# A change to a kernel

A Trainium2 kernel in raw Bass. Each change is traced through the code before it is run; then its result is given, and at the end why.

## The inputs

From the reference program:

~~~python
D_MODEL = 1024
BATCH = 1
SEQ = 512
DEPTH = 2
N_HEADS = 16
N_KV_HEADS = 2
HEAD_DIM = 64
GROUP = N_HEADS // N_KV_HEADS
ROT_DIM = HEAD_DIM // 4
ROPE_THETA = 500000.0
WINDOW = 128
BLOCK = 128
CONV_CH = D_MODEL // 2
CONV_WIDTH = 31
D_FF = -(-(8 * D_MODEL) // (3 * 256)) * 256
EPS = 1e-6
Q_W = N_HEADS * HEAD_DIM
KV_W = N_KV_HEADS * HEAD_DIM
IN_W = Q_W + 2 * KV_W + 2 * CONV_CH + 2 * D_MODEL
SPLITS = tuple(int(s) for s in np.cumsum([Q_W, KV_W, KV_W, CONV_CH, CONV_CH, D_MODEL])[:])
DEPTH_2 = 1
EXPAND = 2
D_MIX = EXPAND * D_MODEL
D_SSD = D_MIX // 2
D_SB = D_MIX - D_SSD
N_SSD_HEADS = D_SSD // HEAD_DIM
N_SB_HEADS = D_SB // HEAD_DIM
SSD_GROUPS = 2
SSD_STATE = 128
CONV_WIDTH_2 = 4
D_CONV = D_SSD + 2 * SSD_GROUPS * SSD_STATE
SSD_CHUNK = 128
SB_BLOCK = 128
D_FF_2 = -(-8 * D_MODEL // (3 * 256)) * 256
N_MOD = 6
IN_SPLITS = [int(s) for s in np.cumsum([D_SSD, D_CONV, N_SSD_HEADS, D_SB, D_SB])]
D_IN_PROJ = IN_SPLITS[-1] + D_SB
def setup_inputs(seed=0):
    out = dict(first_inputs(seed))
    for name, value in second_inputs(seed + 1).items():
        if name != "x":
            out[name + "_2"] = value
    return out
def setup_inputs(seed=0):
    import zlib
    import numpy as np
    out = dict(_drawn_inputs(seed))
    spreads = {}
    factors = {'norm_mix': 4.391,
     'q_norm': 8.0,
     'k_norm': 8.0,
     'sinks': 8.0,
     'conv_b': 2.93,
     'conv_ln_g': 5.027,
     'conv_ln_b': 5.571,
     'norm_ffn': 2.827,
     'b_ada_2': 5.878,
     'norm1_w_2': 8.0,
     'conv_b_2': 64.0,
     'd_skip_2': 200.0,
     'ssd_norm_w_2': 173.07,
     'q_norm_w_2': 80.627,
     'k_norm_w_2': 86.918,
     'norm2_w_2': 22.727}
    for name, (base, spread) in spreads.items():
        noise = np.random.default_rng([zlib.crc32(name.encode()), seed]).standard_normal(out[name].shape)
        drawn = base * np.exp(spread * noise) if base else spread * noise
        out[name] = __import__('jax').numpy.asarray(drawn.astype(out[name].dtype))
    for name, factor in factors.items():
        out[name] = (out[name] * factor).astype(out[name].dtype)
    return out
~~~

## The kernel

This version passes the check below. Parts that the changes do not touch are left out, as marked.

~~~python
import concourse.bass as bass
from concourse import mybir
from contextlib import ExitStack
F32, F32R, BF16, I32 = mybir.dt.float32, mybir.dt.float32r, mybir.dt.bfloat16, mybir.dt.int32
ACT, ALU = mybir.ActivationFunctionType, mybir.AluOpType
AX = mybir.AxisListType
P, T, D = 128, 512, 1024
KT = D // P
BLK = T // P
DEPTH = 2
HD, NH = 64, 16
FT = 22
# ... lines 13 to 22 left out
    at, out = 0, {}
# ... lines 24 to 27 left out
LAYER_PARAMS, LAYER_COLS = columns([("norm_mix", KT), ("norm_ffn", KT), ("qk_gain", 9), ("sink", NH),
# ... lines 29 to 34 left out
CONSTS, N_CONSTS = columns([("ident", P), ("ones", P), ("halves", 64), ("later", P), ("keep", P), ("swap", P),
                            ("cos", T), ("sin", T)])
def build(nc, x_t, stream, ada, params, consts, masks, spreads, out_t):
    ctx = ExitStack()
    with ctx:
# ... lines 40 to 50 left out
        tmp = sb("tmp", [P, 6, T])
# ... lines 52 to 55 left out
        rstd_q, rstd_k = root[0:NH, :], rstd[0:NH, :]
# ... lines 57 to 61 left out
        neg_sink = sb("neg_sink", [P, NH])
# ... lines 63 to 66 left out
        with ExitStack() as region:
# ... lines 68 to 72 left out
            v_t, v = sb("v_t", [P, T], F32, region), sb("v", [P, BLK, P], F32, region)
            glu = sb("glu", [P, CT, T + TAPS - 1], F32, region)
            conv = sb("conv", [P, CT, T], F32, region)
            q_floor, k_root, k_rstd = (sb(n, [P, w], F32, region) for n, w in (("q_floor", BLK), ("k_root", 2 * BLK), ("k_rstd", 2 * BLK)))
            q_root, q_scale, q_minus = (sb(n, [P, BLK * NH], F32, region) for n in ("q_root", "q_scale", "q_minus"))
# ... lines 78 to 86 left out
        with ExitStack() as region:
            xc = sb("xc", [P, XT, T], F32, region)
            xg = sb("xg", [P, BLK, D], F32, region)
# ... lines 90 to 92 left out
            with ExitStack() as before_heads:
                bn = sb("bn", [P, 2, BLK, P], F32, before_heads)
# ... lines 95 to 97 left out
                to_end, whole = sb("to_end", [P, BLK, NH], F32, before_heads), sb("whole", [P, BLK, NH], F32, before_heads)
            sb("under_v2", [P, BLK, D], F32, region)
            acs_t = sb("acs_t", [P, T], F32, region)
            dt_acs = sb("dt_acs", [P, 2, BLK, NH], F32, region)
        with ExitStack() as region:
            sh_ = sb("ssd_h", [P, KT, T], F32R, region)
            with ExitStack() as early:
                spread2 = sb("spread2", [NH, 8, P], F32, early)
            sp1 = sb("sp1", [P, 2048], F32, region)
            sl_ = sb("ssd_l", [P, KT, T], F32R, region)
            q2, k2 = sb("q2", [P, KT, T], F32, region), sb("k2", [P, KT, T], F32, region)
            v2 = sb("v2", [P, BLK, D], F32, region)
            ls1 = sb("ls1", [P, 1280], F32, region)
# ... lines 111 to 122 stand in the diff
        hi_ready, lo_ready = stage("hi_ready"), stage("lo_ready")
        used = stage("used")
        eps_ready = stage("eps_ready")
        consts_ready = stage("consts_ready")
        sq_ready, sq_used = stage("sq_ready"), stage("sq_used")
        root_ready, rstd_ready = stage("root_ready"), stage("rstd_ready")
        hh_ready, hl_ready = stage("hh_ready"), stage("hl_ready")
        x_new = stage("x_new")
        lin_free = stage("lin_free")
# ... lines 132 to 154 left out
        logit_ready, abs_ready, log_exp, log1p_ready, soft_ready, cum_ready, weight_ready, o_ready, oh_ready, ol_ready = (
            stage(n) for n in ("logit_ready", "abs_ready", "log_exp", "log1p_ready", "soft_ready", "cum_ready", "weight_ready", "o_ready", "oh_ready", "ol_ready"))
# ... lines 157 to 164 left out
        suffix_ready = stage("suffix_ready")
# ... lines 166 to 178 left out
        minus_later, keep = cst_of("later"), cst_of("keep")
        minus_ones = swap
# ... lines 181 to 193 left out
        SSD_FIRST, SSD_STEP = 2, 6
        TAPS_U, TAPS_Q = [0, 0, 4, 5, 5, 5], [5, 3, 3, 6, 6, 6, 6, 6]
        LN_TMP = [0, 1, 4, 5]
        PAIRS = NH // 2
        def ssd_tile_after(t, i):
            n = SSD_FIRST * KT + SSD_STEP * t + i + 1
            return n // KT - 1 if n % KT == 0 else None
        v_tmp = [root, rstd]
        within = [[tmp[:, 2, :], tmp[:, 3, :]], [cos, sin]]
# ... lines 203 to 208 left out
        def _(sp):
            sp.dma_start(par[:, :], params).then_inc(params_in, 16)
            sp.dma_start(raw[:, 0, :], stream[0]).then_inc(raw_in[0], 16)
            first = CONSTS["keep"][0]
            sp.dma_start(cst[:, 0:first], consts[:, 0:first]).then_inc(consts_in, 16)
            sp.dma_start(raw[:, 1, :], stream[1]).then_inc(raw_in[1], 16)
            sp.dma_start(cst[:, first:], consts[:, first:]).then_inc(tables_in, 16)
# ... lines 216 to 229 left out
        def _(pool):
# ... lines 231 to 246 left out
            def tap(l, j):
# ... lines 248 to 255 left out
                if j == TAPS - 1:
                    pool.wait_ge(pool_linked, added)
                    nc.gpsimd.tensor_scalar(acc, acc, 0.5, par_l(l, "conv_b"), ALU.mult, ALU.add).then_inc(pool_conv, 1)
# ... lines 259 to 274 left out
        def _(act):
            links = [0]
            def link(instruction):
                links[0] += 1
                instruction.then_inc(act_linked, 1)
                act.wait_ge(act_linked, links[0])
# ... lines 281 to 291 left out
            def square(item, src):
                if item >= 2:
                    act.wait_ge(sq_used, item - 1)
                af(tmp[:, item % 2, :], src, ACT.Square).then_inc(sq_ready, 1)
            def root_of(item, dst, src, mean):
                act.wait_ge(sq_used, item)
                af(dst, src, ACT.Sqrt, bias=eps[0:src.shape[0], :], scale=mean).then_inc(root_ready, 1)
            def root_of_sum(n):
                act.wait_ge(sum_ready, n)
                if n <= N1:
                    af(root[:, :], bank[:, 4, :], ACT.Sqrt, bias=eps[:, :], scale=1.0 / D).then_inc(root_ready, 1)
                else:
                    af(rms[:, :], bank[:, 4, 0:BLK], ACT.Sqrt, bias=eps[:, :], scale=1.0 / D).then_inc(root_ready, 1)
# ... lines 305 to 310 left out
            for l in range(DEPTH):
                c0, m0, s0 = l * C_LAYER, l * M_LAYER, l * SQ_LAYER
                for t in range(KT):
# ... lines 314 to 318 left out
                    af(hh[:, t, :], x[:, t, :], ACT.Copy, scale=par_l(l, "norm_mix", t)).then_inc(hh_ready, 1)
# ... lines 320 to 322 left out
                for t in range(CT):
                    round_chunk(c0 + C_U + 2 * t + RW)
                    act.wait_ge(lin_free, m0 + M_U + 2 * t + 1)
                    af(tmp[:, 2 + t % 2, :], tmp[:, 2 + t % 2, :], ACT.Tanh, scale=0.5).then_inc(half_tanh, 1)
# ... lines 327 to 343 left out
                def gate(g):
# ... lines 345 to 347 left out
                    af(th[:, 1 - g // 8, g % 8, :], tmp[:, 2 + g % 2, :], ACT.Tanh, scale=0.5).then_inc(gate_tanh, 1)
# ... lines 349 to 351 left out
                def exps(g):
# ... lines 353 to 358 left out
                    for i in range(4):
                        kv, at = i // 2, n * NH + 2 * (2 * j + i % 2) + i // 2
                        af(prob[:, g % 2, i, lo:], bank[:, b + kv, (i % 2) * 2 * P + lo:(i % 2 + 1) * 2 * P], ACT.Exp,
                           bias=neg_max[:, g % 2, i:i + 1], scale=q_scale[:, at:at + 1], accum_out=den[:, g % 2, i:i + 1])
                    act.wait_ge(max_ready, 2 * (16 * l + g) + 2)
                    af(sink_exp[:, g % 2, :], sink_arg[:, g % 2, :], ACT.Exp).then_inc(exp_ready, 1)
                def merged_hi(m):
                    act.wait_ge(merged, KT * l + m + 1)
                    af(mh[:, m, :], tmp[:, 4 + m % 2, :], ACT.Copy, scale=0.5).then_inc(mh_ready, 1)
# ... lines 368 to 371 left out
                for g in range(16):
# ... lines 373 to 388 left out
                    if g == 11:
                        for t in range(CT):
                            act.wait_ge(conv_normed, CT * l + t + 1)
                            af(conv[:, t, :], conv[:, t, :], ACT.Silu, bias=par_l(l, "ln_b", t), scale=par_l(l, "ln_g", t)).then_inc(silu_ready, 1)
# ... lines 393 to 409 left out
                for t in range(KT):
# ... lines 411 to 414 left out
                    af(hh[:, t, :], x[:, t, :], ACT.Copy, scale=par_l(l, "norm_ffn", t)).then_inc(hh_ready, 1)
                root_of_sum(2 * l + 2)
                cg, mg, pg = c0 + C_GU, l * M_LAYER + M_GU, l * FT
                with act.Fori(0, FT // 2) as i:
                    for p in range(2):
# ... lines 420 to 424 left out
                        af(ah[:, bass.ts(i * 2 + p, T)], tmp[:, 4 + p, :], ACT.Copy).then_inc(ah_ready, 1)
# ... lines 426 to 438 left out
            def scaled_tiles(nu, shift):
                n = nu - N1
                def scale(t):
# ... lines 442 to 444 left out
                    af(tmp[:, 4 + t % 2, :], tmp[:, 2 + t % 2, :], ACT.Identity,
                       bias=mod[:, shift + t:shift + t + 1], scale=mod_gain[:, n, t:t + 1]).then_inc(scaled, 1)
# ... lines 447 to 452 left out
            link(af(touched[:, :], eps[:, :], ACT.Sqrt))
# ... lines 454 to 459 left out
            af(neg_a[:, :], par_m("a_log"), ACT.Exp).then_inc(neg_a_ready, 1)
            for i in range(XT):
# ... lines 462 to 464 left out
                af(xc[:, i, :], xc[:, i, :], ACT.Silu, bias=par_m("conv_b", i)).then_inc(xc_ready, 1)
            round_chunk(CB + B_DT + RW)
            act.wait_ge(lin_free, MB + M_DT + 1)
            link(af(acs_t[:, :], dt_t[:, :], ACT.Abs))
            link(af(acs_t[:, :], acs_t[:, :], ACT.Exp, scale=-1.0))
            af(acs_t[:, :], acs_t[:, :], ACT.Ln, bias=1.0).then_inc(dt_log, 1)
            for t in range(KT):
                act.wait_ge(used, CB + B_Z + t + 1)
                round_chunk(CB + B_Z + t + RW)
                if t == 3:
                    act.wait_ge(end_ready, 1)
                    af(whole[:, :, :].rearrange("p a b -> p (a b)"), bank[:, 5, 0:BLK * NH], ACT.Exp)
                    act.wait_ge(end_diff, 1)
                    af(to_end[:, :, :], to_end[:, :, :], ACT.Exp).then_inc(end_exp, 1)
# ... lines 479 to 490 left out
            def put_v(t):
                act.wait_ge(v2_turned, t + 1)
                af(v2[:, :, t * P:t * P + P], bank[:, 7, :].rearrange("p (a b) -> p a b", a=BLK), ACT.Copy).then_inc(v2_out, 1)
            for t in range(KT):
                for e in range(2):
                    act.wait_ge(run_diff, 2 * t + e + 1)
                    af(within[t % 2][e], within[t % 2][e], ACT.Exp).then_inc(diff_exp, 1)
# ... lines 498 to 500 left out
                for e in range(2):
                    af(across[e], bank[:, e, :], ACT.Exp).then_inc(run_exp, 1)
# ... lines 503 to 515 left out
            act.dma_start(spread2[:, :, :], spreads[0:NH, 0:8, :]).then_inc(spread2_in, 16)
# ... lines 517 to 519 left out
            for i in range(16):
# ... lines 521 to 523 left out
                square(SB + S_HEADS + i, q2[:, i, :] if i < 8 else k2[:, i - 8, :])
                if i == 8:
                    root_of(SB + S_HEADS + 8, rstd_q, bank[0:NH, 6, :], 1.0 / HD)
            root_of(SB + S_HEADS + 16, rstd_k, bank[0:NH, 7, :], 1.0 / HD)
            for t in range(SSD_FIRST):
                act.wait_ge(used, CB + B_WO + t + 1)
                round_chunk(CB + B_WO + t + RW)
            def heads_out(t):
                act.wait_ge(o_ready, t + 1)
# ... lines 533 to 548 stand in the diff
                        act.wait_ge(used, CB + B_WO + m + 1)
                        round_chunk(CB + B_WO + m + RW)
            heads_out(PAIRS - 1)
            link(af(touched[:, :], eps[:, :], ACT.Sqrt))
            for t in range(KT):
                act.wait_ge(used, CB + B_WO + KT + t + 1)
                round_chunk(CB + B_WO + KT + t + RW)
                act.wait_ge(x_new, XN + t + 1)
                square(SB + S_NORM2 + t, x[:, t, :])
# ... lines 558 to 560 left out
            with act.Fori(0, FT // 2) as i:
                for p in range(2):
# ... lines 563 to 567 left out
                    af(ah[:, bass.ts(i * 2 + p, T)], tmp[:, 4 + p, :], ACT.Copy).then_inc(ah_ready, 1)
# ... lines 569 to 573 left out
        def _(dve):
            links = [0]
            tt, ts, stt = nc.vector.tensor_tensor, nc.vector.tensor_scalar, nc.vector.scalar_tensor_tensor
            roots = [0]
            def link(instruction):
                links[0] += 1
                instruction.then_inc(dve_linked, 1)
                dve.wait_ge(dve_linked, links[0])
            def invert(dst, src):
                roots[0] += 1
                dve.wait_ge(root_ready, roots[0])
                nc.vector.reciprocal(dst, src).then_inc(rstd_ready, 1)
                dve.wait_ge(rstd_ready, roots[0])
            def add_square(item, t):
# ... lines 588 to 590 left out
                if t == 1:
                    tt(root[:, :], tmp[:, item % 2, :], tmp[:, 1 - item % 2, :], ALU.add).then_inc(sq_used, 2)
                else:
                    dve.wait_ge(sq_used, item + t)
                    tt(root[:, :], root[:, :], tmp[:, (item + t) % 2, :], ALU.add).then_inc(sq_used, 1)
            nc.vector.memset(eps[:, :], EPS).then_inc(eps_ready, 1)
            dve.wait_ge(params_in, 16)
            for l in range(DEPTH):
                c0, m0 = l * C_LAYER, l * M_LAYER
                def gained_rest(nu, t, gain):
                    dve.wait_ge(hh_ready, 8 * nu + t + 1)
                    stt(hl[:, t, :], x[:, t, :], gain, hh[:, t, :].bitcast(F32), ALU.mult, ALU.subtract).then_inc(hl_ready, 1)
# ... lines 603 to 606 left out
                def modulation():
                    dve.wait_ge(mod_sum, l + 1)
                    tt(mod[:, 24 * l:24 * l + 24], bank[:, 0, 0:24], par_m("b_ada", 24 * l, 24), ALU.add).then_inc(mod_ready, 1)
# ... lines 610 to 617 left out
                link(ts(neg_sink[:, :], par_l(l, "sink", 0, NH), -1.0, None, ALU.mult))
                link(nc.vector.memset(glu[:, :, 0:TAPS - 1], 0.0))
                dve.wait_ge(sum_ready, 2 * l + 1)
                ts(q_floor[:, :], bank[:, 5, 0:BLK], HD * EPS / D, HD * EPS * EPS, ALU.mult, ALU.add)
# ... lines 622 to 624 left out
                def taps(n):
                    for t, j in own[tapped[0]:tapped[0] + n]:
                        w, acc = par_l(l, "conv_w", t * TAPS + j), bank[:, 4 + t, :]
                        if j == 0:
                            link(ts(acc, glu[:, t, 0:T], w, None, ALU.mult))
                        else:
                            link(stt(acc, glu[:, t, j:j + T], w, acc, ALU.mult, ALU.add))
                        if j == TAPS - 1:
                            ts(conv[:, t, :], acc, 0.5, par_l(l, "conv_b", t), ALU.mult, ALU.add).then_inc(conv_ready, 1)
                    tapped[0] += n
                for t in range(CT):
# ... lines 636 to 649 left out
                    stt(glu[:, t, TAPS - 1:], tmp[:, 2 + t % 2, :], 1.0, tmp[:, 5, :], ALU.add, ALU.mult).then_inc(glu_ready, 1)
# ... lines 651 to 660 left out
                for t in range(KT):
# ... lines 662 to 666 left out
                    stt(q[:, t, :], bank[:, M_Q[t] % 4, :], gain, cos, ALU.mult, ALU.mult).then_inc(lin_free, 1)
                    if t:
                        turned_q(t - 1)
                    if t == 1:
                        invert(k_rstd[:, :], k_root[:, :])
                        nc.vector.tensor_copy(tmp[:, 2, :].rearrange("p (a b) -> p a b", b=HD), k_rstd[:, :].unsqueeze(2).to_broadcast([P, 2 * BLK, HD])).then_inc(k_wide, 1)
                        dve.wait_ge(k_spread, l + 1)
                        dve.wait_ge(lin_free, m0 + M_K + 1)
                        stt(k[:, :], k[:, :], par_l(l, "qk_gain", 0), bank[:, M_KSPREAD % 4, :], ALU.mult, ALU.mult).then_inc(lin_free, 1)
                    if t == 2:
# ... lines 677 to 679 left out
                        tt(k[:, :], k[:, :], tmp[:, 3, :], ALU.add).then_inc(k_ready, 1)
# ... lines 681 to 692 left out
                nc.vector.tensor_copy(v[:, :, :], bank[:, M_VT % 4, :].rearrange("p (a b) -> p a b", a=BLK)).then_inc(lin_free, 1)
# ... lines 694 to 700 left out
                def maxima(g):
# ... lines 702 to 711 left out
                    tt(pairs_of(sink_arg[:, s, :]), of_heads(par_l(l, "sink", 0, NH)), pairs_of(neg_max[:, s, :]), ALU.add).then_inc(max_ready, 1)
# ... lines 713 to 720 left out
                def gate_attention(m):
                    dve.wait_ge(gate_tanh, 16 * l + m + 1)
                    stt(q[:, m, :], th[:, 1, m, :], 1.0, q[:, m, :], ALU.add, ALU.mult).then_inc(gated, 1)
# ... lines 724 to 726 left out
                def gate_conv(m, b):
# ... lines 728 to 732 left out
                    stt(th[:, 0, m, :], th[:, 0, m, :], 1.0, bank[:, b, :], ALU.add, ALU.mult).then_inc(co_out, 1)
                def merge(m):
# ... lines 735 to 739 left out
                    tt(tmp[:, 4 + m % 2, :], th[:, 0, m, :], q[:, m, :], ALU.add).then_inc(merged, 1)
                def merged_rest(m):
                    dve.wait_ge(mh_ready, KT * l + m + 1)
                    stt(ml[:, m, :], tmp[:, 4 + m % 2, :], 0.5, mh[:, m, :].bitcast(F32), ALU.mult, ALU.subtract).then_inc(ml_ready, 1)
                maxima(0)
                normalise(0)
                for g in range(16):
                    if g == 7:
                        dve.wait_ge(mean_ready, l + 1)
                        ts(tmp[:, 5, :], bank[:, 6, :], -1.0 / (CT * P), None, ALU.mult).then_inc(mean_out, 1)
                    if g == 9:
                        dve.wait_ge(ln_summed, l + 1)
                        ts(tmp[:, 5, :], bank[:, 6, :], 1.0 / (CT * P), EPS, ALU.mult, ALU.add).then_inc(var_out, 1)
                    if g < 15:
                        maxima(g + 1)
                    if g == 6:
# ... lines 756 to 759 left out
                        tt(tmp[:, 5, :], tmp[:, 4, :], tmp[:, 5, :], ALU.add).then_inc(conv_summed, 1)
                    if g == 7:
                        dve.wait_ge(mean_out, l + 1)
                        for t in range(CT):
                            tt(conv[:, t, :], conv[:, t, :], tmp[:, 5, :], ALU.add).then_inc(centred, 1)
                    if g == 8:
# ... lines 766 to 768 left out
                        tt(tmp[:, 0, :], tmp[:, 0, :], tmp[:, 4, :], ALU.add).then_inc(sq_used, CT)
# ... lines 770 to 806 left out
                for t in range(KT):
                    dve.wait_ge(used, c0 + C_WO + t + 1)
                    tt(x[:, t, :], x[:, t, :], bank[:, t % 4, :], ALU.add).then_inc(x_new, 1)
# ... lines 810 to 816 left out
                with dve.Fori(0, FT // 2) as i:
                    for p in range(2):
# ... lines 819 to 829 left out
                        tt(al[:, bass.ts(i * 2 + p, T)], tmp[:, 4 + p, :], ah[:, bass.ts(i * 2 + p, T)].bitcast(F32), ALU.subtract).then_inc(al_ready, 1)
                dve.wait_ge(cond_ready, 1)
                for a in range(24):
# ... lines 833 to 835 left out
                    if kk:
                        stt(acc, w, c_k, acc, ALU.mult, ALU.add).then_inc(ada_used, 1)
                    else:
                        ts(acc, w, c_k, None, ALU.mult).then_inc(ada_used, 1)
                    dve.wait_ge(ada_used, 24 * l + a + 1)
                for t in range(KT):
# ... lines 842 to 845 left out
                    tt(x[:, t, :], x[:, t, :], bank[:, t, :], ALU.add).then_inc(x_new, 1)
# ... lines 847 to 856 left out
            def scaled_tiles(nu, shift, half):
                n = nu - N1
                link(stt(mod_gain[:, n, :], mod[:, shift + 8:shift + 16], 1.0, par_m(half, 0, KT), ALU.add, ALU.mult))
                ts(q_gain[:, :], par_m("q_gain"), HD ** -0.5, None, ALU.mult).then_inc(mod_ready, 1)
# ... lines 861 to 888 left out
            ts(dt_t[:, :], bank[:, (MB + M_DT) % 4, :], par_m("dt_bias"), None, ALU.add).then_inc(lin_free, 1)
# ... lines 890 to 899 left out
            nc.vector.tensor_copy(dt_acs[:, :, :, :].rearrange("p a b c -> p (a b c)"), bank[:, 4, 0:2 * BLK * NH]).then_inc(dt_acs_ready, 1)
# ... lines 901 to 903 left out
            tt(to_end[:, :, :].rearrange("p a b -> p (a b)"), bank[:, 5, 0:BLK * NH], acs_n.rearrange("p a b -> p (a b)"), ALU.subtract).then_inc(end_diff, 1)
            for g in range(2):
                dve.wait_ge(cb_ready, g + 1)
                tt(cb[:, g, :].rearrange("p (a b) -> p a b", a=BLK), bank[:, 6, :].rearrange("p (a b) -> p a b", a=BLK) if g == 0 else bank[:, 7, :].rearrange("p (a b) -> p a b", a=BLK),
                                 keep.unsqueeze(1).to_broadcast([P, BLK, P]), ALU.mult).then_inc(cb_out, 1)
# ... lines 909 to 917 left out
            per_head = lambda ap: ap.unsqueeze(2).to_broadcast([P, NH, HD])
            for b in range(3):
# ... lines 920 to 926 left out
                else:
                    dve.wait_ge(state_out, b)
                    link(tt(heads_of(carried[:, b, :]), heads_of(carried[:, b - 1, :]), per_head(whole[:, b, :]), ALU.mult))
                    tt(carried[:, b, :], carried[:, b, :], st, ALU.add).then_inc(state_out, 1)
            blocks_of = lambda ap: ap.rearrange("p (a b) -> p a b", a=BLK)
            def run_differences(t):
# ... lines 933 to 935 left out
                for e in range(2):
                    h, dst = 2 * t + e, within[t % 2][e]
                    link(tt(blocks_of(dst), blocks_of(bank[:, e, :]), acs_n[:, :, h].unsqueeze(2).to_broadcast([P, BLK, P]), ALU.subtract))
                    ts(dst, dst, 0.0, None, ALU.min).then_inc(run_diff, 1)
            def finish_y(t):
                dve.wait_ge(y_ready, t + 1)
                link(stt(xc[:, t, :], xc[:, t, :], par_m("d_skip", t), bank[:, 2 + t % 2, :], ALU.mult, ALU.add))
# ... lines 943 to 945 left out
            for t in range(KT):
                g = t // 4
                for e in range(2):
                    dve.wait_ge(diff_exp, 2 * t + e + 1)
                    tt(within[t % 2][e], within[t % 2][e], cb[:, g, :], ALU.mult).then_inc(within_ready, 1)
# ... lines 951 to 962 left out
            for t in range(KT):
                stt(z[:, t, :], z[:, t, :], par_m("ssd_norm", t), rstd[:, :] if t < 4 else tmp[:, 2, :], ALU.mult, ALU.mult).then_inc(y_normed, 1)
# ... lines 965 to 967 left out
            def norm_head(i):
                dst, gain = (q2[:, i, :], q_gain[:, :]) if i < 8 else (k2[:, i - 8, :], par_m("k_gain"))
                dve.wait_ge(rb2_ready, i + 1)
                stt(dst, dst, gain, bank[:, 4 + i % 2, :], ALU.mult, ALU.mult).then_inc(qk2_normed, 1)
# ... lines 972 to 978 left out
                if i in (11, 12, 13, 14):
                    norm_head(2 * (i - 11))
                    norm_head(2 * (i - 11) + 1)
            def add_ssd(t):
                dve.wait_ge(used, CB + B_WO + t + 1)
                stt(x[:, t, :], bank[:, 6, :], mod[:, 16 + t:17 + t], x[:, t, :], ALU.mult, ALU.add).then_inc(ssd_added, 1)
            invert(rstd_k, rstd_k)
            add_ssd(0)
# ... lines 987 to 1005 stand in the diff
            def add_ssd_after(t, i):
                if ssd_tile_after(t, i) is not None:
# ... lines 1008 to 1019 stand in the diff
            heads_out(PAIRS - 1)
            for t in range(KT):
                dve.wait_ge(used, CB + B_WO + KT + t + 1)
                stt(x[:, t, :], bank[:, (MB + M_OUT + t) % 4, :], mod[:, 16 + t:17 + t], x[:, t, :], ALU.mult, ALU.add).then_inc(x_new, 1)
                if t:
                    add_square(SB + S_NORM2, t - 1)
            add_square(SB + S_NORM2, KT - 1)
            scaled_tiles(N2, 24, "norm2")
            cg, pg = CB + B_GU, DEPTH * FT
            with dve.Fori(0, FT // 2) as i:
                for p in range(2):
# ... lines 1031 to 1035 left out
                    tt(al[:, bass.ts(i * 2 + p, T)], tmp[:, 4 + p, :], ah[:, bass.ts(i * 2 + p, T)].bitcast(F32), ALU.subtract).then_inc(al_ready, 1)
            for t in range(KT):
# ... lines 1038 to 1041 left out
                stt(x[:, t, :], bank[:, t, :], mod[:, 40 + t:41 + t], x[:, t, :], ALU.mult, ALU.add).then_inc(x_new, 1)
        @block.tensor
        def _(pe):
            mm = nc.tensor.matmul
            def three(dst, slot, blk, xh, xl, start, stop):
                w = slice(blk * P, blk * P + P)
                mm(dst, wh[:, slot, w], xh, start=start, stop=False)
                mm(dst, wh[:, slot, w], xl, start=False, stop=False)
                return mm(dst, wl[:, slot, w], xh, start=False, stop=stop)
# ... lines 1051 to 1056 left out
            def sum_squares(item, dst, weights, start, stop):
                pe.wait_ge(sq_ready, item + 1)
                mm(dst, weights, tmp[:, item % 2, :], start=start, stop=stop).then_inc(sq_used, 1)
            def sum_of_squares(last_item):
                pe.wait_ge(sq_used, last_item + 1)
                mm(bank[:, 4, :], ones, root[:, :], start=True, stop=True).then_inc(sum_ready, 1)
            def sum_both_ways(last_item):
                pe.wait_ge(sq_used, last_item + 1)
                mm(bank[:, 4, :], ones, root[:, :], start=True, stop=True)
                for b in range(BLK):
                    last = mm(bank[:, 5, b:b + 1], root[:, b * P:b * P + P], ones[:, 0:1], start=True, stop=True)
                last.then_inc(sum_ready, 1)
            def spread_rms(n):
                for b in range(BLK):
                    last = mm(bank[:, 4, b:b + 1], root[:, b * P:b * P + P], ones[:, 0:1], start=True, stop=True)
                last.then_inc(sum_ready, 1)
                pe.wait_ge(rstd_ready, RB + 1 if n == 0 else RB + 6)
                for b in range(BLK):
                    last = mm(bank[:, 5, b * P:b * P + P], rms[:, b:b + 1].to_broadcast([P, P]), ident, start=True, stop=True)
                last.then_inc(rms_spread, 1)
            def modulation(l):
                pe.wait_ge(x_new, 16 * l + 9)
                pe.wait_ge(ada_used, 24 * (l + 1))
                for f in range(24):
                    last = mm(bank[:, 0, f:f + 1], ada_acc[:, f // KT, (f % KT) * P:(f % KT) * P + P], ones[:, 0:1], start=True, stop=True)
                last.then_inc(mod_sum, 1)
            pe.wait_ge(consts_in, 16)
            for l in range(DEPTH):
# ... lines 1085 to 1095 left out
                def head_sums(i):
# ... lines 1097 to 1099 left out
                    for n in range(BLK):
                        at = KSUM + 2 * n if i == 0 else QSUM + n * NH + 2 * (i - 1)
                        last = mm(bank[:, 4, at:at + 2], tmp[:, (s0 + SQ_QK + i) % 2, n * P:n * P + P], halves[:, 30:32], start=True, stop=True)
                    last.then_inc(sq_used, 1)
                def swap_q(t):
                    pe.wait_ge(lin_free, m0 + max(M_SWAP[t] - 3, M_Q[t] + 1))
                    mm(bank[:, M_SWAP[t] % 4, :], swap, tmp[:, 4 + t % 2, :], start=True, stop=True).then_inc(q_swapped, 1)
# ... lines 1107 to 1119 left out
                for t in range(1, KT):
# ... lines 1121 to 1129 left out
                    if t == 2:
                        pe.wait_ge(lin_free, m0 + M_KSPREAD + 1)
                        mm(bank[:, M_KSWAP % 4, :], swap, k[:, :], start=True, stop=True).then_inc(k_swapped, 1)
# ... lines 1133 to 1181 left out
                for g in range(16):
                    n, j = group(g)
                    if g == 7:
                        pe.wait_ge(conv_summed, l + 1)
                        pe.wait_ge(gate_free, 16 * l + g + EARLY_GATES)
                        mm(bank[:, 6, :], ones, tmp[:, 5, :], start=True, stop=True).then_inc(mean_ready, 1)
                    if g == 9:
                        pe.wait_ge(sq_used, s0 + SQ_LN + CT)
                        pe.wait_ge(gate_free, 16 * l + g + EARLY_GATES)
                        mm(bank[:, 6, :], ones, tmp[:, LN_TMP[0], :], start=True, stop=True).then_inc(ln_summed, 1)
# ... lines 1192 to 1359 left out
            halves_of = [slice(0, HD), slice(HD, P)]
            running(0)
            for t in range(KT):
# ... lines 1363 to 1373 left out
                for b in range(BLK):
                    at = slice(b * P, b * P + P)
                    for e, half in enumerate(halves_of):
                        mm(bank[half, 2 + t % 2, at], xg[:, b, t * P + e * HD:t * P + e * HD + HD], within[t % 2][e][:, at],
                           start=b == 0, stop=b == 0, skip_group_check=True)
                pe.wait_ge(across_ready, 2 * t + 2)
                for b in range(1, BLK):
                    at = slice(b * P, b * P + P)
                    for e, half in enumerate(halves_of):
                        last = mm(bank[half, 2 + t % 2, at], carried[:, b - 1, t * P + e * HD:t * P + e * HD + HD], across[e][:, at],
                                  start=False, stop=True, skip_group_check=True)
# ... lines 1385 to 1389 left out
            def spread_heads(i):
# ... lines 1391 to 1395 left out
                mm(bank[:, 4 + i % 2, :], spread2[:, i % 8, :], rstd_q if i < 8 else rstd_k, start=True, stop=True).then_inc(rb2_ready, 1)
            def head_squares(i):
# ... lines 1398 to 1400 left out
                sum_squares(SB + S_HEADS + i, bank[0:NH, 6 + i // 8, :], halves[:, 30 - 2 * j:46 - 2 * j], j == 0, j == 7)
            for i in range(16):
                if i < 4:
                    pe.wait_ge(y_out, KT)
                    pe.wait_ge(run_exp, NH)
# ... lines 1406 to 1416 left out
            def ssd_block(n):
                t, kk = n // KT, n % KT
                c = CB + B_WO + t
                if kk == 0:
                    pe.wait_ge(lo_ready, c + 1)
                    if t:
                        pe.wait_ge(ssd_added, t)
                    else:
                        pe.wait_ge(ssdl_ready, KT)
                        pe.wait_ge(qk2_normed, 8)
                last = three(bank[:, 6, :], c % RW, kk, sh_[:, kk, :], sl_[:, kk, :], kk == 0, kk == KT - 1)
                if kk == KT - 1:
                    last.then_inc(used, 1)
            for n in range(KT):
                ssd_block(n)
            for n in range(KT):
                spread_heads(8 + n)
                ssd_block(KT + n)
            def logits(t):
                if t == 0:
# ... lines 1437 to 1473 stand in the diff
                    pe.wait_ge(v2_out, KT)
                for j in range(BLK):
                    for e, half in enumerate(halves_of):
                        at = SB_AT[j]
                        last = mm(bank[half, 7, j * P:T], v2[:, j, t * P + e * HD:t * P + e * HD + HD], soft[e][:, at:at + T - j * P],
                                  start=j == 0, stop=j == 3)
                last.then_inc(o_ready, 1)
# ... lines 1481 to 1500 stand in the diff
                tile(c, c % RW, (MB + M_OUT + t) % 4, hh, hl, (lambda kk: pe.wait_ge(ol_ready, kk + 1)) if t == 0 else lambda kk: None)
            pe.wait_ge(sq_used, SB + S_NORM2 + KT)
            spread_rms(1)
            pe.wait_ge(x_new, XN + 8)
            cg, pg = CB + B_GU, DEPTH * FT
            for s in range(4):
                pe.wait_ge(ffn_act, pg + s // 2 - 1)
                tile(cg + s, (cg + s) % RW, s, hh, hl, (lambda kk: pe.wait_ge(hl_ready, 8 * N2 + kk + 1)) if s == 0 else lambda kk: None)
            with pe.Fori(1, FT // 2) as i:
# ... lines 1510 to 1515 left out
            down(cd, cd % RW, bass.ts(0, T), True, False, (ffn_act, pg + FT))
            pe.wait_ge(al_ready, pg + FT)
            with pe.Fori(0, (FT - 2) // RW) as i:
                for s in range(RW):
                    down(i * RW + (cd + 1 + s), (cd + 1 + s) % RW, bass.ts(i * RW + (1 + s), T), False, False)
            down(cd + FT - 1, (cd + FT - 1) % RW, bass.ts(FT - 1, T), False, True)
def arrange(inputs):
    import numpy as np
    f = {name: np.asarray(a) for name, a in inputs.items()}
    heads = np.arange(NH * HD).reshape(NH, HD)
    pairs = np.stack([heads[:NH // 2], heads[NH // 2:]], axis=1).reshape(-1)
# ... lines 1527 to 1534 left out
    for l in range(DEPTH):
        w = f["w_in"][l]
        at = np.cumsum([0, NH * HD, P, P, CT * P, CT * P, D, D])
# ... lines 1538 to 1544 left out
        cols += [col(f["norm_mix"][l]), col(f["norm_ffn"][l]), two(f["k_norm"][l]), np.repeat(two(f["q_norm"][l]), 8, axis=1),
                 np.broadcast_to(f["sinks"][l][None], (P, NH)),
# ... lines 1547 to 1549 left out
    at = np.cumsum([0, D, XT * P, NH, D, D, D])
    wz, wxbc, wdt, wq, wk, wv = (w[:, a:b] for a, b in zip(at[:-1], at[1:]))
    wdt = np.concatenate([wdt, np.zeros((D, HD - NH), w.dtype)] * 2, axis=1)
# ... lines 1553 to 1555 left out
    few = lambda v: np.concatenate([v, np.zeros(HD - NH, v.dtype)] * 2)[:, None]
# ... lines 1557 to 1594 left out
    row, tile_, at = np.arange(32)[:, None, None], np.arange(16)[None, :, None], i[None, None, :]
# ... lines 1596 to 1612 left out
~~~

## The check

Each version is built for the chip and then run in the instruction-level simulator with its race detector on. The run must end, and the outputs must be finite and agree with the reference within bounds. A version can fail by a data race, a semaphore race, a deadlock, NaN or inf, wrong values, a read of memory that it has not written, or a refusal by the build. The simulator fills memory that was never written with NaN and refuses most reads of bytes that still belong to an earlier tile.

## Change 1, to the kernel above

~~~diff
--- before.py
+++ after.py
@@ -111,12 +111,14 @@
         bank = ctx.enter_context(nc.psum_tensor("bank", [P, 8, T], F32))
         flat = bank[:, :, :].rearrange("p a t -> p (a t)")
         tmp_flat = tmp[:, :, :].rearrange("p a t -> p (a t)")
-        SB_AT, SB_ALL = {0: 0, 1: 512, 3: 896, 2: 1024}, 1280
-        SB_BASE = [0, 3 * T]
+        SB_AT, SB_ALL, SB_FIRST = {0: 0, 1: 512, 2: 896, 3: 1152}, 1280, 896
+        SB_BANK = [{j: (3 * e + min(j, 2)) * T + (2 * P if j == 3 else 0) for j in range(BLK)} for e in range(2)]
+        part_at = [slice(SB_FIRST, SB_ALL), slice(0, SB_FIRST)]
+        part_cols = [SB_ALL - SB_FIRST, SB_FIRST]
         soft = [tmp_flat[:, 0:SB_ALL], sp1[:, 0:SB_ALL]]
         log1p = [tmp_flat[:, SB_ALL:2 * SB_ALL], ls1[:, :]]
-        later_soft = [tmp_flat[:, 2 * SB_ALL:2 * SB_ALL + 3 * P], sp1[:, SB_ALL:SB_ALL + 3 * P]]
-        logit = [flat[:, at:at + SB_ALL] for at in SB_BASE]
+        later_soft = [tmp_flat[:, 2 * SB_ALL:2 * SB_ALL + 4 * P], sp1[:, SB_ALL:SB_ALL + 4 * P]]
+        logit = [[flat[:, SB_BANK[e][2]:SB_BANK[e][2] + part_cols[0]], flat[:, SB_BANK[e][0]:SB_BANK[e][0] + part_cols[1]]] for e in range(2)]
         params_in, consts_in, tables_in, masks_in = (stage(n) for n in ("params_in", "consts_in", "tables_in", "masks_in"))
         x_in = [stage(f"x_in{i}") for i in range(4)]
         raw_in = [stage(f"raw_in{i}") for i in range(RR)]
@@ -533,16 +535,21 @@
                 af(hh[:, t, :], bank[:, 7, :], ACT.Copy).then_inc(oh_ready, 1)
             for t in range(PAIRS):
                 for e in range(2):
-                    act.wait_ge(abs_ready, 2 * t + e + 1)
-                    af(log1p[e], log1p[e], ACT.Exp, scale=-1.0).then_inc(log_exp, 1)
+                    for p in range(2):
+                        act.wait_ge(abs_ready, 4 * t + 2 * e + p + 1)
+                        af(log1p[e][:, part_at[p]], log1p[e][:, part_at[p]], ACT.Exp, scale=-1.0).then_inc(log_exp, 1)
                 for e in range(2):
-                    act.wait_ge(log_exp, 2 * t + e + 1)
-                    af(log1p[e], log1p[e], ACT.Ln, bias=1.0).then_inc(log1p_ready, 1)
+                    for p in range(2):
+                        act.wait_ge(log_exp, 4 * t + 2 * e + p + 1)
+                        af(log1p[e][:, part_at[p]], log1p[e][:, part_at[p]], ACT.Ln, bias=1.0).then_inc(log1p_ready, 1)
                 if t:
                     heads_out(t - 1)
                 for e in range(2):
-                    act.wait_ge(cum_ready, 2 * t + e + 1)
-                    af(soft[e], logit[e], ACT.Exp).then_inc(weight_ready, 1)
+                    for p in range(2):
+                        if p == 0:
+                            act.wait_ge(suffix_ready, 4 * t + 2 * e + 1)
+                        act.wait_ge(cum_ready, 4 * t + 2 * e + p + 1)
+                        af(soft[e][:, part_at[p]], logit[e][p], ACT.Exp).then_inc(weight_ready, 1)
                 for i in range(SSD_STEP):
                     m = ssd_tile_after(t, i)
                     if m is not None:
@@ -987,19 +994,23 @@
             for i in range(8, 16):
                 norm_head(i)
             add_ssd(1)
-            def absolute(t, e):
+            def absolute(t, e, p):
                 dve.wait_ge(logit_ready, 2 * t + e + 1)
-                ts(log1p[e].bitcast(I32), logit[e].bitcast(I32), 0x7FFFFFFF, None, ALU.bitwise_and).then_inc(abs_ready, 1)
-            def softplus(t, e):
-                dve.wait_ge(log1p_ready, 2 * t + e + 1)
+                ts(log1p[e][:, part_at[p]].bitcast(I32), logit[e][p].bitcast(I32), 0x7FFFFFFF, None, ALU.bitwise_and).then_inc(abs_ready, 1)
+            def softplus(t, e, p):
+                dve.wait_ge(log1p_ready, 4 * t + 2 * e + p + 1)
                 if t:
                     dve.wait_ge(o_ready, t)
-                stt(soft[e], logit[e], 0.0, log1p[e], ALU.max, ALU.add).then_inc(soft_ready, 1)
-                dve.wait_ge(soft_ready, 2 * t + e + 1)
+                stt(soft[e][:, part_at[p]], logit[e][p], 0.0, log1p[e][:, part_at[p]], ALU.max, ALU.add).then_inc(soft_ready, 1)
+                dve.wait_ge(soft_ready, 4 * t + 2 * e + p + 1)
                 s1, s2, s3 = (soft[e][:, SB_AT[j]:SB_AT[j] + T - j * P] for j in (1, 2, 3))
-                link(tt(later_soft[e][:, 2 * P:3 * P], s2[:, P:2 * P], s3, ALU.add))
-                tt(later_soft[e][:, 0:P], s1[:, P:2 * P], s2[:, 0:P], ALU.add)
-                tt(later_soft[e][:, P:2 * P], s1[:, 2 * P:3 * P], later_soft[e][:, 2 * P:3 * P], ALU.add).then_inc(suffix_ready, 1)
+                if p == 0:
+                    nc.vector.tensor_copy(later_soft[e][:, 3 * P:4 * P], s2[:, 0:P])
+                    tt(later_soft[e][:, 2 * P:3 * P], s2[:, P:2 * P], s3, ALU.add).then_inc(suffix_ready, 1)
+                else:
+                    dve.wait_ge(suffix_ready, 4 * t + 2 * e + 1)
+                    tt(later_soft[e][:, 0:P], s1[:, P:2 * P], later_soft[e][:, 3 * P:4 * P], ALU.add)
+                    tt(later_soft[e][:, P:2 * P], s1[:, 2 * P:3 * P], later_soft[e][:, 2 * P:3 * P], ALU.add).then_inc(suffix_ready, 1)
             def heads_out(t):
                 dve.wait_ge(oh_ready, t + 1)
                 tt(hl[:, t, :], bank[:, 7, :], hh[:, t, :].bitcast(F32), ALU.subtract).then_inc(ol_ready, 1)
@@ -1008,12 +1019,14 @@
                     add_ssd(ssd_tile_after(t, i))
             nc.vector.memset(minus_ones, -1.0).then_inc(minus_ready, 1)
             for t in range(PAIRS):
-                absolute(t, 0)
-                absolute(t, 1)
+                for e in range(2):
+                    absolute(t, e, 0)
+                    absolute(t, e, 1)
                 add_ssd_after(t, 1)
-                softplus(t, 0)
-                softplus(t, 1)
                 add_ssd_after(t, 3)
+                for e in range(2):
+                    softplus(t, e, 0)
+                    softplus(t, e, 1)
                 if t:
                     heads_out(t - 1)
                 add_ssd_after(t, 5)
@@ -1437,37 +1450,43 @@
                     pe.wait_ge(qk2_normed, 16)
                     pe.wait_ge(lin_free, MB + M_OUT)
                 else:
-                    pe.wait_ge(weight_ready, 2 * t)
-                for j in (0, 1, 3, 2):
+                    pe.wait_ge(weight_ready, 4 * t - 1)
+                for j in (2, 3, 1, 0):
                     n = T - j * P
+                    if j == 1 and t:
+                        pe.wait_ge(weight_ready, 4 * t)
                     for e, half in enumerate(halves_of):
-                        at = SB_BASE[e] + SB_AT[j]
+                        at = SB_BANK[e][j]
                         mm(flat[:, at:at + n], k2[half, t, j * P:j * P + P], q2[half, t, j * P:T], start=j != 3, stop=False, skip_group_check=True)
                 for e in range(2):
-                    for j in (0, 1, 3, 2):
-                        at = SB_BASE[e] + SB_AT[j]
+                    for j in (2, 3, 1, 0):
+                        at = SB_BANK[e][j]
                         last = mm(flat[:, at:at + P], ident_bf[:, :], diag_mask[:, :], start=False, stop=True, skip_group_check=True)
                     last.then_inc(logit_ready, 1)
             def later_sums(h):
                 e = h % 2
-                pe.wait_ge(soft_ready, h + 1)
+                def within(j):
+                    at, n = SB_BANK[e][j], T - j * P
+                    return mm(flat[:, at:at + n], minus_later, soft[e][:, SB_AT[j]:SB_AT[j] + n], start=False, stop=True, skip_group_check=True)
+                def after(j, first, end, src):
+                    at = SB_BANK[e][j]
+                    return mm(flat[:, at + first * P:at + end * P], minus_ones, src, start=False, stop=True, skip_group_check=True)
+                pe.wait_ge(soft_ready, 2 * h + 1)
                 if h == 0:
                     pe.wait_ge(minus_ready, 1)
-                for j in (2, 3, 1, 0):
-                    at, n = SB_BASE[e] + SB_AT[j], T - j * P
-                    src = soft[e][:, SB_AT[j]:SB_AT[j] + n]
-                    last = mm(flat[:, at:at + n], minus_later, src, start=False, stop=True, skip_group_check=True)
-                    if j == 1:
-                        pe.wait_ge(suffix_ready, h + 1)
-                    if j < 3:
-                        nxt = SB_AT[j + 1]
-                        last = mm(flat[:, at + P:at + 2 * P], minus_ones, soft[e][:, nxt:nxt + P], start=False, stop=True, skip_group_check=True)
-                    if j < 2:
-                        last = mm(flat[:, at + 2 * P:at + n], minus_ones, later_soft[e][:, 0:2 * P] if j == 0 else later_soft[e][:, 2 * P:3 * P],
-                                  start=False, stop=True, skip_group_check=True)
-                last.then_inc(cum_ready, 1)
+                within(2)
+                within(3)
+                after(2, 1, 2, soft[e][:, SB_AT[3]:SB_AT[3] + P]).then_inc(cum_ready, 1)
+                pe.wait_ge(soft_ready, 2 * h + 2)
+                within(1)
+                within(0)
+                after(1, 1, 2, later_soft[e][:, 3 * P:4 * P])
+                after(0, 1, 2, soft[e][:, SB_AT[1]:SB_AT[1] + P])
+                pe.wait_ge(suffix_ready, 2 * h + 2)
+                after(1, 2, 3, later_soft[e][:, 2 * P:3 * P])
+                after(0, 2, 4, later_soft[e][:, 0:2 * P]).then_inc(cum_ready, 1)
             def values(t):
-                pe.wait_ge(weight_ready, 2 * t + 2)
+                pe.wait_ge(weight_ready, 4 * t + 4)
                 if t:
                     pe.wait_ge(ol_ready, t)
                 else:
@@ -1481,20 +1500,17 @@
             for t in range(PAIRS):
                 n = SSD_FIRST * KT + SSD_STEP * t
                 logits(t)
-                ssd_block(n)
-                ssd_block(n + 1)
-                if t:
-                    values(t - 1)
-                ssd_block(n + 2)
-                ssd_block(n + 3)
+                cover = 4 if ssd_tile_after(t, 3) is not None else 2
+                for i in range(SSD_STEP):
+                    if i == cover and t:
+                        values(t - 1)
+                    ssd_block(n + i)
                 later_sums(2 * t)
                 later_sums(2 * t + 1)
-                ssd_block(n + 4)
-                ssd_block(n + 5)
             values(PAIRS - 1)
             for t in range(KT):
                 if t < 4:
-                    pe.wait_ge(weight_ready, NH)
+                    pe.wait_ge(weight_ready, 2 * NH)
                 else:
                     pe.wait_ge(x_new, XN + t - 3)
                 c = CB + B_WO + KT + t
~~~

### Trace

**Step 1. Inventory.**
- Hunk 1: `SB_AT` becomes {0:0, 1:512, 2:896, 3:1152}. `SB_BANK`, `part_at`, `part_cols` are new, `later_soft` grows from 3P to 4P columns, and `logit[e]` becomes two views.
- Hunk 2 (ACT): Exp, Ln and the weight Exp run per (e, p). Waits on `abs_ready`, `log_exp`, `suffix_ready` and `cum_ready` are recounted.
- Hunk 3 (DVE): `absolute` and `softplus` take p. There is a new `tensor_copy`, the `link` goes, and `suffix_ready` rises once per part.
- Hunk 4 (DVE): the loop is reordered, with both early `add_ssd_after` calls before softplus.
- Hunk 5 (PE): `logits` block order, a split `weight_ready` wait, a rewritten `later_sums`, and `values` waits 4t+4.
- Hunk 6 (PE): all six ssd blocks precede `later_sums`, `values` sits at `cover`, and the tail waits 2*NH.

**Step 2. Layout.** For e=0, block 0 is at 0 (512 columns, bank 0), block 1 at 512 (384, bank 1), block 2 at 1024 (256, bank 2), block 3 at 1280 (128, bank 2). For e=1 these are in banks 3, 4, 5, 5. View p=0 is flat[1024:1408], 384 columns, matching soft 896:1280. View p=1 is flat[0:896], matching soft 0:896, since blocks 0 and 1 are contiguous in both. No matmul output crosses a bank. In `tmp_flat`, 2560+512 = 3072 = 6*512, an exact fit. In `sp1`, 1280+512 = 1792, below 2048. `spread2` covers 4 KiB and may lie under `sp1` columns 0:1024, which the new columns 1664:1792 do not reach.

**Step 3. Accumulate bits.** `start=j != 3` in order 2, 3, 1, 0: block 2 clears the bits of bank 2, then block 3 without start finds clear bits at columns 256:384 and overwrites. Blocks 1 and 0 have banks to themselves. Every later mask or sum matmul uses start=False on set bits. Could a clear hit an open partial sum? Only block 3 shares a bank, and it comes after the clear. The bits are right.

**Step 4. Counts of the element stages.** DVE issues e0p0, e0p1, e1p0, e1p1, so `abs_ready` at (t,e,p) is 4t+2e+p+1, as ACT waits. For t=0 these are 1..4, for t=3 13..16, for t=7 29..32. `log_exp`, `log1p_ready`, `soft_ready`, `suffix_ready`, `cum_ready` and `weight_ready` also rise four per t in the same order. PE waits `soft_ready` 2h+1 and 2h+2; with h=2t+e those are 4t+2e+1 and +2. Each semaphore is raised by one engine among the printed lines, so no wait can be met by a different part's increment.

**Step 5. Arithmetic of the sums.** Key block 2 at query block 3 needs s3: `after(2, 1, 2, soft[e][:, SB_AT[3]...])`. Key 1 at query 2 needs s2[0:P], which is the copy in later 3P:4P. Key 1 at query 3 needs s2[P:2P]+s3, later 2P:3P. Key 0 at query 1 needs s1[0:P]; at query 2 s1[P:2P]+s2[0:P]; at query 3 s1[2P:3P]+s2[P:2P]+s3. The last two are later 0:2P, written to `after(0, 2, 4, ...)`. Every term appears once, with the same widths.

**Step 6. May ACT overwrite soft part 0 too early?** The weight Exp for p=0 writes soft 896:1280. PE's readers, `within(2)`, `within(3)` and `after(2...)`, all precede `cum_ready` 2h+1. DVE's readers are the copy of s2 and the tt of s2 and s3; ACT waits `suffix_ready` 4t+2e+1, which that tt raises behind the copy. Part 1's later work reads `later_soft[e][:, 3P:4P]` instead of s2. For p=1, PE waits `suffix_ready` 2h+2 before the last sums and only then raises `cum_ready` 2h+2, so the DVE reads of s1 have ended too.

**Step 7. Is the copy visible to PE?** `after(1, 1, 2, later_soft[e][:, 3P:4P])` stands before the wait on `suffix_ready` 2h+2; only `soft_ready` 2h+2 precedes it. That count is raised by the p=1 `stt`, queued after the copy and the tt. The Trainium skill's PSUM page calls the VectorE queue strict FIFO, and its VectorE page says the next op, if it is held, does not start until the pipe empties. That page warns about a same-engine read right behind a write, but the reader here is PE, behind a semaphore raised by the completion of a second later DVE instruction. DVE's own read of the copy in p=1 follows `dve.wait_ge(suffix_ready, 4 * t + 2 * e + 1)`, again on the instruction behind the copy. The same wait replaces the lost `link` for later 2P:3P. Both are ordered.

**Step 8. Reuse at the next t.** The copy of t=1 overwrites later 3P:4P, read by PE in `later_sums(0)` or `(1)`. `softplus` first waits `o_ready` ≥ t, from `values(t-1)`, which PE issues after those sums. The same wait protects the weights in `soft`. `absolute(t+1)` overwrites `log1p`, whose reader, the softplus stt, was waited on by `soft_ready`.

**Step 9. PSUM neighbours.** While DVE runs softplus p=1 on banks 3e and 3e+1, PE writes bank 3e+2, and ACT reads bank 3e+2 only after `cum_ready` while PE writes the other two. In `logits(t)`, `weight_ready` ≥ 4t-1 means e1p0 has been read, so banks 2 and 5 are free; e1p1 may still be reading banks 3 and 4. PE touches those only at j=1, after `pe.wait_ge(weight_ready, 4 * t)`. DVE's `absolute(t,0,*)` reads banks 0..2 while PE masks banks 3..5. No bank is shared at any of these points.

**Step 10. Can the new order deadlock?** `ssd_tile_after` gives (1,1)→2, (2,3)→3, (3,5)→4, (5,1)→5, (6,3)→6, (7,5)→7.
- t=0: six blocks, n=16..21, no values; the DVE softplus has no `o_ready` wait.
- t=1: blocks 22, 23 finish tile 2; values(0); block 24 waits `ssd_added` 3, raised by `add_ssd_after(1, 1)` ahead of softplus.
- t=2: n=28..31 finish tile 3, cover=4, values(1), then block 32 waits `ssd_added` 4. DVE raises it in `add_ssd_after(2, 3)`, now ahead of softplus; it does not need `later_sums(4)`. The moved call is what avoids a cycle.
- t=3: tile 4 ends at block 39; its add follows softplus, but block 40 belongs to t=4.
- t=6 repeats t=2 with block 56 and count 7; t=7 ends at block 63.

`values(t-1)` needs `ol_ready` t-1, raised during iteration t-1. Does block 32 lack a rounded chunk? The value of `RW` and the body of `round_chunk` are left out. Even with RW=2, tile 4's chunk is rounded by ACT for m=2 at the end of iteration 1, and tile 7's for m=5 at the end of iteration 5, both before need. Larger rings round earlier. The printed lines hold no cycle.

**Step 11. Operands and tail.** `absolute` reads PSUM as int32 and writes SBUF; the softplus stt has one PSUM tensor input; the copy is SBUF to SBUF. All are legal. The local function `within` hides the outer list only inside `later_sums`. The tail waits 2*NH = 32 = 4*8, the full total of weights, before writing banks 0..3.

**Step 12. Weighing.** Layout, counts, reuse and block order all close. The riskiest new access is PE's read of the copied s2 before its suffix wait, closed by `pe.wait_ge(soft_ready, 2 * h + 2)` through the in-order DVE queue. What remains is the left-out code, such as some other user of a recounted semaphore. The forecast is a pass.

Verdict before the run: it passes the check (chance of passing: 88 in 100).

### Result

The version passed the check. It also gave the right result on a Trainium2 chip.

## Why change 1 passed

A near version failed with a data race:

~~~text
RaceCondition: Single-core race (core 0)
WRITE(tmp) without proper synchronization with prior op READ(tmp) which is PE instruction #7513, but this WRITE is only synchronized with PE instructions through #7510.
Prior Instruction I-11754 :  PE Matmult out=[dt.float32@bank_set+640:[[4096, 128], [1, 128]]] in=[dt.float32@tmp_set+896:[[3072, 128], [1, 128]], dt.float32@cst_set+576:[[1728, 128], [1, 128]]] start_tensor_calc=False stop_tensor_calc=True tile_size=(128, 128) tile_position=(0, 0) 
[cut]
~~~

From that version to this one:

~~~diff
--- before.py
+++ after.py
@@ -118,5 +118,5 @@
         soft = [tmp_flat[:, 0:SB_ALL], sp1[:, 0:SB_ALL]]
         log1p = [tmp_flat[:, SB_ALL:2 * SB_ALL], ls1[:, :]]
-        later_soft = [tmp_flat[:, 2 * SB_ALL:2 * SB_ALL + 3 * P], sp1[:, SB_ALL:SB_ALL + 3 * P]]
+        later_soft = [tmp_flat[:, 2 * SB_ALL:2 * SB_ALL + 4 * P], sp1[:, SB_ALL:SB_ALL + 4 * P]]
         logit = [[flat[:, SB_BANK[e][2]:SB_BANK[e][2] + part_cols[0]], flat[:, SB_BANK[e][0]:SB_BANK[e][0] + part_cols[1]]] for e in range(2)]
         params_in, consts_in, tables_in, masks_in = (stage(n) for n in ("params_in", "consts_in", "tables_in", "masks_in"))
@@ -547,5 +547,6 @@
                 for e in range(2):
                     for p in range(2):
-                        act.wait_ge(suffix_ready, 4 * t + 2 * e + 2)
+                        if p == 0:
+                            act.wait_ge(suffix_ready, 4 * t + 2 * e + 1)
                         act.wait_ge(cum_ready, 4 * t + 2 * e + p + 1)
                         af(soft[e][:, part_at[p]], logit[e][p], ACT.Exp).then_inc(weight_ready, 1)
@@ -1005,8 +1006,9 @@
                 s1, s2, s3 = (soft[e][:, SB_AT[j]:SB_AT[j] + T - j * P] for j in (1, 2, 3))
                 if p == 0:
+                    nc.vector.tensor_copy(later_soft[e][:, 3 * P:4 * P], s2[:, 0:P])
                     tt(later_soft[e][:, 2 * P:3 * P], s2[:, P:2 * P], s3, ALU.add).then_inc(suffix_ready, 1)
                 else:
-                    tt(later_soft[e][:, 0:P], s1[:, P:2 * P], s2[:, 0:P], ALU.add)
                     dve.wait_ge(suffix_ready, 4 * t + 2 * e + 1)
+                    tt(later_soft[e][:, 0:P], s1[:, P:2 * P], later_soft[e][:, 3 * P:4 * P], ALU.add)
                     tt(later_soft[e][:, P:2 * P], s1[:, 2 * P:3 * P], later_soft[e][:, 2 * P:3 * P], ALU.add).then_inc(suffix_ready, 1)
             def heads_out(t):
@@ -1479,5 +1481,5 @@
                 within(1)
                 within(0)
-                after(1, 1, 2, soft[e][:, SB_AT[2]:SB_AT[2] + P])
+                after(1, 1, 2, later_soft[e][:, 3 * P:4 * P])
                 after(0, 1, 2, soft[e][:, SB_AT[1]:SB_AT[1] + P])
                 pe.wait_ge(suffix_ready, 2 * h + 2)
~~~

The weak place is the early weight `Exp` of part 0. It writes `soft[e]` columns 896:1280 once `cum_ready` reaches `4 * t + 2 * e + 1`, while PE still has the sums of blocks 1 and 0 to do.

In the near version one of those sums read `soft[e][:, SB_AT[2]:SB_AT[2] + P]`, columns 896:1024. PE issues it behind the `cum_ready` increment that releases the `Exp`. The message shows this read: input `tmp_set+896`, output `bank_set+640`, which is `after(1, 1, 2, ...)` for e=0. The write is ordered only through #7510. Counting back from #7513 over `within(0)` and `within(1)` reaches `after(2, 1, 2, ...)`, which carries the increment. The message does not name the writer; the ACT `Exp` of part 0 is likely.

This version reads `later_soft[e][:, 3 * P:4 * P]` instead. The copy precedes the part 1 `stt` on the DVE queue, and PE waits for `soft_ready` at `2 * h + 2`. The p=1 add also uses the copy, so ACT needs only the part 0 `suffix_ready` count, which covers the DVE reads of s2. The deciding rule comes from code and message: a wait on an increment orders nothing that its engine issues later.

The trace in hindsight. The forecast was right. Steps 6 and 7 decided it: PE's last read of part 0 precedes its `cum_ready` count, and the copy is complete before PE reads it. Step 10 has one false statement, "The moved call is what avoids a cycle". Softplus waits for `log1p_ready`, `o_ready`, `soft_ready` and `suffix_ready`, none raised by `later_sums`. At t=2 its `o_ready` count of 2 comes from `values(1)`, ahead of block 32, so an add behind softplus would still be reached. Step 1 has a small slip: the ACT wait on `suffix_ready` is new in hunk 2, not recounted. The result settles the doubt in step 12 about other users of the recounted semaphores for this run. Step 10's ring size rested on left-out lines, but its smallest-case count holds.

To carry over. When one completion count is split so that a buffer part can be overwritten early, list every reader of that part on every engine and check that each stands before the new increment or is covered by another wait.
